# A change to a kernel

A Trainium2 kernel in Tile. Each change is traced through the code before it is run; then its result is given, and at the end why.

## The inputs

From the reference program:

~~~python
D_MODEL = 1024
BATCH = 1
SEQ = 512
DEPTH = 1
GRID_W = 64
CTX_LEN = 256
D_INNER = 2 * D_MODEL
HEAD_DIM = 64
N_HEADS = D_INNER // HEAD_DIM
N_GROUPS = 8
HPG = N_HEADS // N_GROUPS
D_STATE = 128
SSM_CONV = 4
SSM_PAD = (2, 1)
CHUNK = 128
D_CONF = D_MODEL
CONF_KERNEL = 31
CONF_PAD = (CONF_KERNEL // 2, CONF_KERNEL // 2)
EPS = 1e-6
GN = N_GROUPS * D_STATE
X_END = D_INNER
B_END = X_END + GN
C_END = B_END + GN
DT_END = C_END + 2 * N_HEADS
Z_END = DT_END + D_INNER
GLU_END = Z_END + 2 * D_CONF
CG_END = GLU_END + D_CONF
IN_COLS = CG_END + 2 * D_MODEL
kernel_name = 'hybrid_ssd_conformer_prefix_block'
_first_inputs = setup_inputs
_narrow_inputs = setup_inputs
~~~

The reference program's inputs, by name, type and shape:

~~~text
x: float32 [1, 512, 1024]
c: float32 [1, 1024]
ctx: float32 [1, 256, 1024]
c_ctx: float32 [1024]
w_mod: float32 [1, 1024, 3072]
b_mod: float32 [1, 3072]
norm_w: float32 [1, 1024]
w_in: float32 [1, 1024, 11328]
ssm_conv_w: float32 [1, 4, 4096]
ssm_conv_b: float32 [1, 4096]
dt_bias: float32 [1, 2, 32]
a_log: float32 [1, 2, 32]
d_skip: float32 [1, 32]
ssm_norm_w: float32 [1, 2048]
w_out_ssm: float32 [1, 2048, 1024]
conf_conv_w: float32 [1, 31, 1024]
conf_conv_b: float32 [1, 1024]
conf_ln_w: float32 [1, 1024]
conf_ln_b: float32 [1, 1024]
w_out_conf: float32 [1, 1024, 1024]
w_out: float32 [1, 1024, 1024]
final_norm_w: float32 [1024]
~~~

## The kernel

This version passes the check below. Parts that the changes do not touch are left out, as marked.

~~~python
from contextlib import ExitStack
import concourse.bass as bass
import concourse.tile as tile
from concourse import mybir
from concourse.masks import make_identity
from concourse._compat import with_exitstack
F32 = mybir.dt.float32
F32R = mybir.dt.float32r
AF = mybir.ActivationFunctionType
ALU = mybir.AluOpType
PSUM = bass.MemoryType.PSUM
DRAM = bass.MemoryType.DRAM
P = 128
D = 1024
KO = D // P
L = 512
LC = 256
LT = L + LC
NG = 8
R = 4
NCH = L // P
NCC = LC // P
EPS = 1e-6
GRID = 64
ROWS = L // GRID
TAPS = 31
UPAD = GRID + TAPS - 1
CW = L + LC + 6
CO = CW - 3
CX = L + 3
PACK = [
# ... lines 32 to 34 left out
OFF = {}
# ... lines 36 to 39 left out
NPACK = _o
OPEN = (("dt", 0), ("xs", 0), ("xs", 1))
LAB = 4
EARLY = {0: 0, 2: 1, 4: 2, 6: 3}
def block_order():
    order = [("dt", 0)]
    n2 = 0
    for g in range(NG):
        order += [("xs", 2 * g), ("xs", 2 * g + 1), ("B", g), ("C", g), ("z", 2 * g), ("z", 2 * g + 1)]
        if g in EARLY:
            order += [("gb", EARLY[g]), ("ga", EARLY[g])]
        else:
            order += [("g2", n2)]
            n2 += 1
    ne = len(EARLY)
    order += [("g2", n2), ("g2", n2 + 1)]
    n2 += 2
    for i in range(KO - ne):
        order += [("gb", ne + i), ("ga", ne + i), ("cg", 2 * i), ("cg", 2 * i + 1), ("g1", 2 * i), ("g1", 2 * i + 1)]
        if n2 + i < KO:
            order += [("g2", n2 + i)]
    for d in range(KO):
        order += [("ws0", d), ("mg", d), ("ws1", d)]
    for d in range(KO):
        order += [("wc", d), ("wo", d)]
    return order
ORDER = block_order()
@with_exitstack
def hybrid_block(ctx: ExitStack, tc: tile.TileContext, x, cx, pack, wmod, bgate, wall, fnw, out):
    nc = tc.nc
    V, S, T, G = nc.vector, nc.scalar, nc.tensor, nc.gpsimd
    const = ctx.enter_context(tc.tile_pool(name="const", bufs=1))
    dram = ctx.enter_context(tc.tile_pool(name="dram", bufs=1, space=DRAM))
    wpool = ctx.enter_context(tc.tile_pool(name="wpool", bufs=2))
    hx_stack = ExitStack()
    hpool = hx_stack.enter_context(tc.tile_pool(name="hpool", bufs=1, side="right"))
    pk = const.tile([P, NPACK], F32, name="pk")
    nc.sync.dma_start(out=pk, in_=pack)
    cwh = pk[:, OFF["confw"][0]:OFF["confw"][0] + OFF["confw"][1]].rearrange("p (k t) -> p k t", t=TAPS)
    V.tensor_scalar(cwh, cwh, 0.5, None, op0=ALU.mult)
    def pv(name):
        o, w = OFF[name]
        return pk[:, o:o + w]
    ident = const.tile([P, P], F32, name="ident")
    make_identity(nc, ident)
    tu = const.tile([P, P], F32, name="tu")
    tl = const.tile([P, P], F32, name="tl")
    ones = const.tile([P, P], F32, name="ones")
    G.memset(ones, 1.0)
    G.affine_select(out=tu, in_=ones, compare_op=ALU.is_ge, fill=0.0, base=0, pattern=[[1, P]], channel_multiplier=-1)
    G.affine_select(out=tl, in_=ones, compare_op=ALU.is_ge, fill=0.0, base=0, pattern=[[-1, P]], channel_multiplier=1)
    epsc = const.tile([P, 1], F32, name="epsc")
    G.memset(epsc, EPS)
    dtT = const.tile([P, 2, NCH + NCC, NG * R], F32, name="dtT")
    laN = const.tile([P, 2, NCH, NG * R], F32, name="laN")
    wend = const.tile([P, 2, NCH + NCC, NG * R], F32, name="wend")
    dec = const.tile([P, NCH - 1, 2, NG * R], F32, name="dec")
    ssq = const.tile([P, NG, NCH], F32, name="ssq")
    la_d = dram.tile([NCH, NG, 2 * R, P], F32, name="la_d")
    rs_d = dram.tile([NG, NCH, P], F32, name="rs_d")
    y_d = dram.tile([2 * NG, P, L], F32, name="y_d")
    cg_d = dram.tile([KO, P, L], F32, name="cg_d")
    cv_d = dram.tile([KO, P, L], F32, name="cv_d")
    m1d = dram.tile([KO, P, L], F32, name="m1_d")
    t2d = dram.tile([KO, P, L], F32, name="t2_d")
    scs = const.tile([P, KO, 2, 2], F32R, name="scs")
    wctr = [0]
    def follow(ins, prev):
        tc.add_manual_dep(ins.ins, prev.ins.name,
                          mybir.DependencyInfo(mybir.DependencyClass.NoSync, mybir.DependencyReason.DATA),
                          reason="activation table order")
    loaded = []
    def prefetch(pool=wpool, tag="raw", bufs=2, queue=nc.sync):
        i = wctr[0]
        wctr[0] += 1
        raw = pool.tile([P, KO * P], F32, name="raw", tag=tag, bufs=bufs)
        queue.dma_start(out=raw, in_=wall[i])
        loaded.append((ORDER[i], raw))
    def wraw(kind, idx, *where):
        if not loaded:
            prefetch(*where)
        what, raw = loaded.pop(0)
        assert what == (kind, idx), (what, kind, idx)
        return raw
    def wblock(kind, idx):
        raw = wraw(kind, idx).rearrange("p (k c) -> p k c", k=KO)
        hi = wpool.tile([P, KO, P], F32R, name="whi", tag="whi", bufs=3)
        lo = wpool.tile([P, KO, P], F32R, name="wlo", tag="wlo", bufs=3)
        with tc.high_priority():
            S.copy(hi, raw)
            V.tensor_sub(lo, raw, hi.bitcast(F32))
        return hi, lo
    def evac(dst, src):
        with tc.high_priority():
            S.copy(dst, src)
    def split(dst_hi, dst_lo, src):
        S.copy(dst_hi, src)
        V.tensor_sub(dst_lo, src, dst_hi.bitcast(F32))
    def log_exp_table(after):
        t = S.preload_act_table_set("natural_log_exp_and_others")
        follow(t, after)
        return t
    def rsqrt_small(pool, tag, v, scale, after=None):
        n = v.shape[1]
        m = pool.tile([P, n], F32, name=tag + "m", tag=tag + "m")
        V.tensor_scalar(m, v, scale, EPS, op0=ALU.mult, op1=ALU.add)
        r = pool.tile([P, n], F32, name=tag + "r", tag=tag + "r")
        i = S.activation(r, m, AF.Ln)
        if after is not None:
            follow(i, after)
        S.activation(r, r, AF.Exp, scale=-0.5)
        t = pool.tile([P, n], F32, name=tag + "t", tag=tag + "t")
        V.tensor_mul(t, r, r)
        V.tensor_mul(t, t, m)
        V.tensor_scalar(t, t, -0.5, 1.5, op0=ALU.mult, op1=ALU.add)
        V.tensor_mul(r, r, t)
        return r
    hx = [hpool.tile([P, KO, L], F32R, name=f"hx{i}") for i in range(2)]
    hc_stack = ExitStack()
    hcpool = hc_stack.enter_context(tc.tile_pool(name="hcpool", bufs=1, side="right"))
    hc = [hcpool.tile([P, KO, LC], F32R, name=f"hc{i}") for i in range(2)]
    pp = ctx.enter_context(tc.tile_pool(name="pp", bufs=1, space=PSUM, reuse_waits="tile"))
    pxt, pxn = ["px"], [0]
    def acc_tile():
        pxn[0] += 1
        tag = pxt[pxn[0] % len(pxt)]
        return pp.tile([P, L], F32, name="px", tag=tag, bufs=2 if tag == "px" else 1)
    taps, opened = [], {}
    def fill(n):
        while n > 0 and taps:
            try:
                next(taps[0])
                n -= 1
            except StopIteration:
                taps.pop(0)
    def conv_in(pool, pp, d):
        pb, _ = proj(pp, "gb", d)
        th = pool.tile([P, L], F32, name="th", tag="gt", bufs=GT[0])
# ... lines 178 to 181 left out
        up = pool.tile([P, ROWS, UPAD], F32, name="up", tag="up", bufs=2)
# ... lines 183 to 188 left out
    def conv_taps(pool, d, up, done):
        ac = [pool.tile([P, ROWS, GRID], F32, name=f"ac{i}", tag=f"ac{i}", bufs=AC[0]) for i in range(2)]
        S.activation(ac[0], up[:, :, 0:GRID], AF.Identity, scale=cwh[:, d, 0:1], bias=pv("confb")[:, d:d + 1])
        S.mul(ac[1], up[:, :, 1:1 + GRID], cwh[:, d, 1:2])
        for t in range(2, TAPS):
            a = ac[t % 2]
            V.scalar_tensor_tensor(out=a, in0=up[:, :, t:t + GRID], scalar=cwh[:, d, t:t + 1], in1=a, op0=ALU.mult, op1=ALU.add)
            if t % 2:
                yield
        V.tensor_add(ac[0], ac[0], ac[1])
        done(d, ac[0].rearrange("p r w -> p (r w)"))
    GT, AC = [1], [1]
    def proj(pool, kind, idx, with_ctx=False):
        if (kind, idx) in opened:
            return opened.pop((kind, idx))
        hi, lo = wblock(kind, idx)
        px = acc_tile()
        pc = None
        if with_ctx:
            pc = pool.tile([P, L], F32, name="pc", tag="pc", bufs=1)[:, 0:LC]
        for k in range(KO):
            first, last = k == 0, k == KO - 1
            T.matmul(px, hi[:, k, :], hx[0][:, k, :], start=first, stop=False)
            T.matmul(px, hi[:, k, :], hx[1][:, k, :], start=False, stop=False)
            if with_ctx:
                T.matmul(pc, hi[:, k, :], hc[0][:, k, :], start=first, stop=False)
                T.matmul(pc, hi[:, k, :], hc[1][:, k, :], start=False, stop=False)
            T.matmul(px, lo[:, k, :], hx[0][:, k, :], start=False, stop=last)
            if with_ctx:
                T.matmul(pc, lo[:, k, :], hc[0][:, k, :], start=False, stop=last)
        return px, pc
    with tc.tile_pool(name="st", bufs=1, reuse_waits="tile") as st:
        xt = st.tile([P, NCH, D], F32, name="xt")
        ct = st.tile([P, NCC, D], F32, name="ct")
        wms = []
        def load_mod(k):
            wm = st.tile([P, KO, 2 * P], F32, name="wm", tag="wm", bufs=4)
            nc.sync.dma_start(out=wm, in_=wmod[k].rearrange("p (k c) -> p k c", k=KO))
            wms.append(wm)
# ... lines 228 to 230 left out
        prefetch()
        load_mod(1)
        prefetch()
        nc.sync.dma_start(out=ct, in_=cx.rearrange("(t p) d -> p t d", p=P))
        load_mod(2)
        load_mod(3)
        sc = st.tile([P, KO, 2], F32, name="sc")
        table = S.activation(sc, pv("cT").rearrange("p (k two) -> p k two", two=2), AF.Silu)
        S.copy(scs[:, :, 0], sc)
        V.tensor_sub(scs[:, :, 1], sc, scs[:, :, 0].bitcast(F32))
        scf = st.tile([P, KO, 32], F32, name="scf")
        V.memset(scf, 0.0)
        V.tensor_copy(scf[:, :, 0:2], sc)
        sel = st.tile([P, 2], F32, name="sel")
        V.tensor_reduce(sel, ident.rearrange("p (j i) -> p i j", j=4)[:, 0:2, :], axis=mybir.AxisListType.X, op=ALU.add)
        table = log_exp_table(table)
        ss = st.tile([P, NCH + NCC], F32, name="ss")
        def square(t, src):
            if t % 2:
                junk = st.tile([P, D], F32, name="junkv", tag="junkv", bufs=1)
                V.scalar_tensor_tensor(out=junk, in0=src, scalar=1.0, in1=src, op0=ALU.mult, op1=ALU.mult, accum_out=ss[:, t:t + 1])
            else:
                junk = st.tile([P, D], F32, name="junk", tag="junk", bufs=1)
                S.activation(junk, src, AF.Square, accum_out=ss[:, t:t + 1])
        def normed(t, src, r):
            if t % 2:
                V.tensor_scalar(src, src, r, None, op0=ALU.mult)
            else:
                S.mul(src, src, r)
        for t in range(NCH):
            square(t, xt[:, t])
        rx = rsqrt_small(st, "rx", ss[:, 0:NCH], 1.0 / D, table)
        for t in range(NCH):
            normed(t, xt[:, t], rx[:, t:t + 1])
        for t in range(NCC):
            square(NCH + t, ct[:, t])
        rc = rsqrt_small(st, "rc", ss[:, NCH:], 1.0 / D, table)
        for t in range(NCC):
            normed(t, ct[:, t], rc[:, t:t + 1])
        grown = []
        for n, (kind, idx) in enumerate(OPEN):
            if n == 0:
                px = pp.tile([P, L], F32, name="px", tag="yd", bufs=1)
                two = pp.tile([P, 2, L], F32, name="pc2", tag="yo", bufs=1)
                pc = two[:, 0, 0:LC]
            else:
                px = acc_tile()
                pc = two[:, 1, 0:LC] if n == 2 else pp.tile([P, L], F32, name="pc", tag="pc", bufs=1)[:, 0:LC]
            opened[(kind, idx)] = (px, pc)
            grown.append((px, pc))
        parts = []
        for k in range(KO):
            wm = wms[k]
            mp = pp.tile([P, L], F32, name="mp", tag="m", bufs=2)
            for i in range(KO):
                j = i % 4
                T.matmul(mp[32 * j:32 * j + 32, 0:2 * P], scf[:, i], wm[:, i], start=(i < 4), stop=(i >= 4))
            if k + 4 < KO:
                load_mod(k + 4)
            ms = st.tile([P, 2 * P], F32, name="ms", tag="ms", bufs=2)
            V.tensor_copy(ms, mp[:, 0:2 * P])
            tp = mp[:, 2 * P:2 * P + 4].rearrange("p (s i) -> p s i", s=2)
            for s_ in range(2):
                T.matmul(tp[:, s_], ms[:, s_ * P:(s_ + 1) * P], sel, start=True, stop=True)
            md = st.tile([P, 2, 2], F32, name="md", tag="md", bufs=2)
            V.tensor_add(md, tp, pv("bmod").rearrange("p (s k) -> p s k", s=2)[:, :, k:k + 1].broadcast_to([P, 2, 2]))
            s1 = st.tile([P, 2], F32, name="s1", tag="s1", bufs=2)
            V.tensor_scalar(s1, md[:, 1], 1.0, pv("normw")[:, k:k + 1], op0=ALU.add, op1=ALU.mult)
            for which, srct, n, dst in ((0, xt, NCH, hx), (1, ct, NCC, hc)):
                hp = pp.tile([P, L], F32, name=f"hp{which}", tag="m", bufs=2)[:, 0:n * P]
                for t in range(n):
                    T.transpose(hp[:, t * P:(t + 1) * P], srct[:, t, k * P:(k + 1) * P], ident)
                hf = st.tile([P, n * P], F32, name=f"hf{which}", tag=f"hf{which}", bufs=2)
                if which:
                    V.tensor_scalar(hf, hp, s1[:, which:which + 1], md[:, 0, which:which + 1], op0=ALU.mult, op1=ALU.add)
                else:
                    S.activation(hf, hp, AF.Identity, scale=s1[:, which:which + 1], bias=md[:, 0, which:which + 1])
                split(dst[0][:, k, :], dst[1][:, k, :], hf)
                for n, (kind, idx) in enumerate(OPEN):
                    if n == len(parts):
                        parts.append(wblock(kind, idx))
                    hi, lo = parts[n]
                    into = grown[n][which]
                    first, last = k == 0, k == KO - 1
                    T.matmul(into, hi[:, k, :], dst[0][:, k, :], start=first, stop=False)
                    T.matmul(into, hi[:, k, :], dst[1][:, k, :], start=False, stop=False)
                    T.matmul(into, lo[:, k, :], dst[0][:, k, :], start=False, stop=last)
    if True:
        with tc.tile_pool(name="dtp", bufs=1, reuse_waits="tile") as dp:
            px, pc = proj(pp, "dt", 0, True)
            M2 = 64
            dr = dp.tile([M2, LT], F32, name="dr")
            S.activation(dr[:, 0:L], px[0:M2, :], AF.Identity, bias=pv("dtb")[0:M2, :])
            S.activation(dr[:, L:LT], pc[0:M2, :], AF.Identity, bias=pv("dtb")[0:M2, :])
            av = dp.tile([M2, 1], F32, name="av")
            S.activation(av, pv("alog")[0:M2, :], AF.Exp)
            na = dp.tile([M2, LT], F32, name="na")
            V.scalar_tensor_tensor(out=na, in0=dr, scalar=-1.0, in1=dr, op0=ALU.mult, op1=ALU.max)
            ee = dp.tile([M2, LT], F32, name="ee")
            S.activation(ee, na, AF.Exp, scale=-1.0)
            uu = dp.tile([M2, LT], F32, name="uu")
            V.tensor_scalar(uu, ee, 1.0, None, op0=ALU.add)
            lnu = dp.tile([M2, LT], F32, name="lnu")
# ... lines 334 to 336 left out
            dtv = dp.tile([M2, LT], F32, name="dtv")
            V.scalar_tensor_tensor(out=dtv, in0=dr, scalar=0.0, in1=lnu, op0=ALU.max, op1=ALU.add)
            da = dp.tile([M2, LT], F32, name="da")
            V.tensor_scalar(da, dtv, av, -1.0, op0=ALU.mult, op1=ALU.mult)
            daT = dp.tile([P, 2, NCH + NCC, NG * R], F32, name="daT")
            for src, dst in ((da, daT), (dtv, dtT)):
                tp = pp.tile([P, NCH + NCC, NG, 2, R], F32, name="tpd", tag="m", bufs=2)
# ... lines 344 to 347 left out
            sl = dp.tile([P, P], F32, name="sl")
            su = dp.tile([P, P], F32, name="su")
            V.tensor_sub(sl, ones, tu)
            V.tensor_sub(su, ones, tl)
            pl = pp.tile([P, 2, NCH, NG * R], F32, name="pl", tag="m", bufs=2)
# ... lines 353 to 355 left out
            lt = pp.tile([M2, L], F32, name="lt", tag="m", bufs=2)
            laP = dp.tile([P, NCH, NG, 2, R], F32, name="laP")
# ... lines 358 to 361 left out
            lts = dp.tile([M2, L], F32, name="lts")
            V.tensor_copy(lts, lt)
            nc.sync.dma_start(out=la_d.rearrange("c g j l -> (g j) c l"), in_=lts.rearrange("p (c l) -> p c l", l=P))
            pr = pp.tile([P, 2, NCH + NCC, NG * R], F32, name="pr", tag="m", bufs=2)
            T.matmul(pr[:, 0], sl, daT[:, 0], start=True, stop=True)
            T.matmul(pr[:, 1], su, daT[:, 1], start=True, stop=True)
            pt = pp.tile([P, 2, NCH + NCC, NG * R], F32, name="pt", tag="m", bufs=2)
# ... lines 369 to 377 left out
        with tc.tile_pool(name="sp", bufs=1, reuse_waits="tile") as sp:
            def conv(px, pc, j, name, bufs):
                n = L + 3 if pc is None else CW
                pad = sp.tile([P, CW], F32, name="pad", tag="pad", bufs=2)
# ... lines 382 to 390 left out
                acc = sp.tile([P, L if pc is None else CO], F32, name=name, tag=name, bufs=bufs)
# ... lines 392 to 398 left out
            def squares():
                while later:
                    g_, z_ = later.pop(0)
                    sq = pp.tile([P, NCH], F32, name="sq", tag="m", bufs=2)
                    V.tensor_add(z_[0], z_[0], z_[1])
                    for c in range(NCH):
                        T.matmul(sq[:, c:c + 1], z_[0][:, c * P:(c + 1) * P], ones[:, 0:1], start=True, stop=True)
                    V.tensor_copy(ssq[:, g_], sq)
            def gate2(n):
                px, _ = proj(pp, "g2", n)
                t2 = sp.tile([P, L], F32, name="t2", tag="gt", bufs=1)
                evac(t2, px)
                follow(S.activation(t2, t2, AF.Tanh, scale=0.5), last)
                nc.scalar.dma_start(out=t2d[n], in_=t2)
            for g in range(NG):
                h0 = g * R
                xs = []
                xtok = sp.tile([P, NCH + NCC, 2, P], F32, name="xtok", tag="xtok", bufs=2)
                btok = sp.tile([P, NCH + NCC, P], F32, name="btok", tag="btok", bufs=1)
                def tokens(a, dst):
                    tp = pp.tile([P, NCH, P], F32, name="tpx", tag="m", bufs=2)
                    for c in range(NCH):
                        T.transpose(tp[:, c], a[:, c * P:(c + 1) * P], ident)
                    S.copy(dst[0], tp)
                    tp = pp.tile([P, NCC, P], F32, name="tpc", tag="m", bufs=2)
                    for c in range(NCC):
                        T.transpose(tp[:, c], a[:, CX + c * P:CX + (c + 1) * P], ident)
                    S.copy(dst[1], tp)
# ... lines 427 to 434 left out
                el = sp.tile([P, 2, 2, L], F32, name="el", tag="el", bufs=1)
                es, las = [], []
                for c in range(NCH):
                    la = sp.tile([P, 2, R, P], F32, name="la", tag="la", bufs=LAB)
                    nc.sync.dma_start(out=la, in_=la_d[c, g].rearrange("j l -> (j l)").unsqueeze(0).broadcast_to([P, 2 * R * P]).rearrange("p (d r l) -> p d r l", d=2, r=R))
                    e = sp.tile([P, R, P], F32, name="e", tag="e", bufs=4)
# ... lines 441 to 458 left out
                for t in range(2):
                    px, _ = proj(pp, "z", 2 * g + t)
                    z = sp.tile([P, L], F32, name="z", tag="z", bufs=2)
# ... lines 462 to 471 left out
                def xw(c, d0, d1):
                    nd = d1 - d0
                    w = sp.tile([P, nd, R, 64], F32, name=f"xw{nd}", tag=f"xw{nd}", bufs=3 if nd == 1 else 2)
                    V.tensor_mul(
                        w,
                        xtok[:, c].rearrange("p t (h q) -> p (t h) q", h=2).unsqueeze(1).broadcast_to([P, nd, R, 64]),
                        wend[:, d0:d1, c, h0:h0 + R].unsqueeze(3).broadcast_to([P, nd, R, 64]))
                    return w
                sts = []
                cp = pp.tile([P, 2, R, 64], F32, name="cp", tag="m", bufs=2)
# ... lines 482 to 484 left out
                s0 = sp.tile([P, 2, R, 64], F32, name="s0", tag="st0", bufs=1)
                evac(s0, cp)
                sts.append(s0)
                for i in range(NCH - 1):
                    cp = pp.tile([P, 2, R, 64], F32, name="cp", tag="m", bufs=2)
                    for d, c in ((0, i), (1, NCH - 1 - i)):
                        w = xw(c, d, d + 1)
                        T.matmul(cp[:, d], btok[:, c], w[:, 0], start=True, stop=True)
                    sn = sp.tile([P, 2, R, 64], F32, name="sn", tag=f"st{i + 1}", bufs=1)
# ... lines 494 to 497 left out
                sps = pp.tile([P, NCH, P], F32, name="sps", tag="m", bufs=2)
                for c in range(NCH):
                    T.matmul(sps[:, c], bt[:, c * P:(c + 1) * P], cT[:, c * P:(c + 1) * P], start=True, stop=True)
                slm = sp.tile([P, NCH, P], F32, name="slm", tag="slm", bufs=1)
                sum_ = sp.tile([P, NCH, P], F32, name="sum_", tag="sum", bufs=1)
# ... lines 503 to 505 left out
                for c in range(NCH):
                    e = es[c]
                    tm = sp.tile([P, R, P], F32, name="tm", tag="tm", bufs=2)
# ... lines 509 to 515 left out
                for t in range(2):
                    yd = pp.tile([P, L], F32, name="yd", tag="yd", bufs=1)
# ... lines 518 to 522 left out
                    yo = pp.tile([P, 2, L], F32, name="yo", tag="yo", bufs=1)
                    for c in range(NCH):
                        cs = slice(c * P, (c + 1) * P)
                        for d in range(2):
                            i = c if d == 0 else NCH - 1 - c
                            T.matmul(yo[:, d, cs], sts[i][:, d, 2 * t:2 * t + 2].rearrange("p h q -> p (h q)"),
                                     cT[:, cs], start=True, stop=True)
                    y = sp.tile([P, L], F32, name="y", tag="y", bufs=2)
# ... lines 531 to 548 left out
        lnp = ln_stack.enter_context(tc.tile_pool(name="lnp", bufs=1, reuse_waits="tile"))
        ln = lnp.tile([P, NCH, D], F32, name="ln")
        bst = lnp.tile([P, NCH, 2, 6], F32, name="bst")
        ypool_stack = ExitStack()
        yp = ypool_stack.enter_context(tc.tile_pool(name="yp", bufs=1, reuse_waits="tile"))
        yhi = yp.tile([P, 2 * NG, L], F32R, name="yhi")
        ylo = yp.tile([P, 2 * NG, L], F32R, name="ylo")
        def gemm3(ps, d, rhi, rlo, between):
            i = 0
            for kind in ("ws0", "ws1"):
                hi, lo = wblock(kind, d)
                for k in range(KO):
                    T.matmul(ps, hi[:, k, :], rhi[:, i], start=(i == 0), stop=False)
                    T.matmul(ps, hi[:, k, :], rlo[:, i], start=False, stop=False)
                    T.matmul(ps, lo[:, k, :], rhi[:, i], start=False, stop=(i == 2 * KO - 1))
                    i += 1
                if kind == "ws0":
                    between()
        GT[0], AC[0] = 2, 2
        ready = []
        def to_tokens_all():
            while ready:
                to_tokens(*ready.pop(0))
        def to_tokens(d, a):
            tp = pp.tile([P, NCH, P], F32, name="tpl", tag="m", bufs=2)
            for t in range(NCH):
                T.transpose(tp[:, t], a[:, t * P:(t + 1) * P], ident)
            S.copy(ln[:, :, d * P:(d + 1) * P], tp)
            if d % 4 == 3:
                for t in range(NCH):
                    V.bn_stats(out=bst[:, t, d // 4], in_=ln[:, t, (d // 4) * 512:(d // 4 + 1) * 512])
        t1 = yp.tile([P, KO, L], F32, name="t1")
        ne = len(EARLY)
        for i in range(KO - ne):
            up, _ = conv_in(yp, pp, ne + i)
            taps.append(conv_taps(yp, ne + i, up, lambda d, a: ready.append((d, a))))
            if i == 0:
                    rs = rsqrt_small(yp, "rg", ssq.rearrange("p g c -> p (g c)"), 1.0 / 256)
                    tp = pp.tile([NG * NCH, P], F32, name="tpr", tag="m", bufs=2)
                    T.transpose(tp, rs, ident)
                    rsT = yp.tile([NG * NCH, P], F32, name="rsT")
                    V.tensor_copy(rsT, tp)
                    nc.sync.dma_start(out=rs_d.rearrange("g c l -> (g c) l"), in_=rsT)
                    for g in range(NG):
                        rb = yp.tile([P, L], F32, name="rb", tag="rb", bufs=2)
                        nc.scalar.dma_start(out=rb, in_=rs_d[g].rearrange("c l -> (c l)").unsqueeze(0).broadcast_to([P, L]))
                        for t in range(2):
                            jj = 2 * g + t
                            yl = yp.tile([P, L], F32, name="yl", tag="yl", bufs=2)
# ... lines 598 to 600 left out
            for k in (2 * i, 2 * i + 1):
                pg, _ = proj(pp, "cg", k)
                zc = yp.tile([P, L], F32, name="zc", tag="gt", bufs=GT[0])
# ... lines 604 to 610 left out
            if n2 + i < KO:
                pg, _ = proj(pp, "g2", n2 + i)
                t2 = yp.tile([P, L], F32, name="t2", tag="gt", bufs=GT[0])
                S.activation(t2, pg, AF.Tanh, scale=0.5)
                nc.scalar.dma_start(out=t2d[n2 + i], in_=t2)
            if i < ne:
                cr = yp.tile([P, L], F32, name="cr", tag="cr", bufs=1)
# ... lines 618 to 622 left out
        vp = ctx.enter_context(tc.tile_pool(name="vp", bufs=1, side="right", reuse_waits="tile"))
        vhi = vp.tile([P, KO, L], F32R, name="vhi")
        vlo = vp.tile([P, KO, L], F32R, name="vlo")
        gp = ctx.enter_context(tc.tile_pool(name="gp", bufs=1, side="right", reuse_waits="tile"))
        gb = gp.tile([P, 2, 512], F32, name="gb")
        gr = gp.tile([3, 2, 512], F32, name="gr")
        nc.scalar.dma_start(out=gr[2:3], in_=bgate.rearrange("o (n c) -> o n c", n=2))
        half = gp.tile([3, P], F32, name="half")
        G.memset(half, 0.5)
        gps = [pp.tile([2, 512], F32, name=f"gps{n}", tag="px", bufs=2) for n in range(2)]
        def gate(i):
            hi, lo = wblock("mg", i)
            for part in (hi, lo):
                for n in range(2):
                    T.matmul(gps[n], scs[:, i, :, 0], part[:, 4 * n:4 * n + 4].rearrange("p k c -> p (k c)"),
                             start=(i == 0 and part is hi), stop=(i == KO - 1 and part is lo))
        for d in range(KO):
            po = pp.tile([P, 2, L], F32, name="po", tag="yo", bufs=1)[:, 0] if d % 2 else pp.tile([P, L], F32, name="po", tag="yd", bufs=1)
            gemm3(po, d, yhi, ylo, lambda: gate(d))
            if d == 0:
                to_tokens_all()
                mv = yp.tile([P, NCH, 2], F32, name="mv")
# ... lines 645 to 649 left out
            if 2 <= d <= 5:
                for k in (2 * d - 4, 2 * d - 3):
                    zc = yp.tile([P, L], F32, name="zcl", tag="cr", bufs=1)
                    nc.scalar.dma_start(out=zc, in_=cg_d[k])
                    tp = pp.tile([P, NCH, P], F32, name="tpb", tag="m", bufs=2)
                    for t in range(NCH):
                        T.transpose(tp[:, t], ln[:, t, k * P:(k + 1) * P], ident)
                    sv = yp.tile([P, L], F32, name="sv", tag="gt", bufs=GT[0])
# ... lines 658 to 663 left out
        for n in range(2):
            V.tensor_copy(gr[0:2, n], gps[n])
            gbp = pp.tile([P, 512], F32, name="gbp", tag="m", bufs=2)
            T.matmul(gbp, half, gr[:, n], start=True, stop=True)
            V.tensor_copy(gb[:, n], gbp)
        ypool_stack.close()
        ln_stack.close()
    with tc.tile_pool(name="fp", bufs=1, reuse_waits="tile") as fp:
        fnb = fp.tile([P, D], F32, name="fnb")
        nc.scalar.dma_start(out=fnb, in_=fnw.broadcast_to([P, D]))
        wh = fp.tile([P, KO, D], F32R, name="wh")
        wl = fp.tile([P, KO, D], F32R, name="wl")
        mhi = fp.tile([P, KO, L], F32R, name="mhi")
        mlo = fp.tile([P, KO, L], F32R, name="mlo")
        for d in range(KO):
# ... lines 679 to 687 left out
            t2 = fp.tile([P, L], F32, name="t2", tag="t2", bufs=1)
            nc.scalar.dma_start(out=t2, in_=t2d[d])
            m1 = fp.tile([P, L], F32, name="m1b", tag="m1b", bufs=1)
            nc.scalar.dma_start(out=m1, in_=m1d[d])
            mg = fp.tile([P, L], F32, name="mg", tag="mg", bufs=1)
# ... lines 693 to 695 left out
        table = log_exp_table(last)
        for t in range(NCH):
            cs = slice(t * P, (t + 1) * P)
            xr = fp.tile([P, D], F32, name="xr", tag="xr", bufs=1)
            nc.scalar.dma_start(out=xr, in_=x[cs, :])
            o = fp.tile([P, D], F32, name="o", tag="o", bufs=2)
            parts = ((0, 512), (512, 512)) if t < NCH - 1 else ((0, 512), (512, 256), (768, 256))
            s2 = fp.tile([P, len(parts)], F32, name="s2", tag=f"s2{len(parts)}", bufs=2)
# ... lines 704 to 712 left out
            sm = fp.tile([P, 1], F32, name="sm", tag="sm", bufs=2)
# ... lines 714 to 724 left out
    xe, be, ce, de = 2048, 3072, 4096, 4160
# ... lines 726 to 730 left out
    def cols(w, i):
        return w[:, i * P:(i + 1) * P].reshape(KO, P, P).transpose(1, 0, 2).reshape(P, KO * P)
    for n, (kind, i) in enumerate(ORDER):
        if kind == "dt":
            wall[n] = cols(dtw, 0)
        elif kind in base:
            b = base[kind]
            wall[n] = cols(w_in[:, b + i * P:b + (i + 1) * P], 0)
        elif kind in ("ws0", "ws1"):
# ... lines 740 to 747 left out
    def chan(v):
        return v.reshape(-1, P).T
    def chan2(w):
        t, ch = w.shape
        return w.T.reshape(ch // P, P, t).transpose(1, 0, 2).reshape(P, -1)
    def small(v):
        p = v[0].reshape(2, 8, 4).transpose(1, 0, 2).reshape(64, 1)
        return np.concatenate([p, np.zeros((64, 1), v.dtype)], axis=0)
    cT = np.stack([chan(f["c"][0]), chan(f["c_ctx"])], axis=2).reshape(P, -1)
    parts = {
        "cT": cT, "normw": chan(f["norm_w"][0]), "convw": chan2(f["ssm_conv_w"][0]), "convb": chan(f["ssm_conv_b"][0]),
        "confw": chan2(f["conf_conv_w"][0]), "confb": chan(f["conf_conv_b"][0]), "lnw": chan(f["conf_ln_w"][0]),
        "lnb": chan(f["conf_ln_b"][0]), "snw": chan(f["ssm_norm_w"][0]), "dsk": chan(np.repeat(f["d_skip"][0], 64)),
        "bmod": chan(f["b_mod"][0][:2 * D]), "dtb": small(f["dt_bias"]), "alog": small(f["a_log"]),
    }
    pack = np.concatenate([parts[n] for n, _ in PACK], axis=1)
    wm = f["w_mod"][0]
# ... lines 765 to 769 left out
def kernel(**inputs):
# ... lines 771 to 775 left out
    args = [nc.dram_tensor(f"in_{k}", a.shape, mybir.dt.from_np(a.dtype), kind="ExternalInput").ap()
            for k, a in arrays.items()]
    o = nc.dram_tensor("out_0", (L, D), F32, kind="ExternalOutput").ap()
# ... lines 779 to 783 left out
~~~

## The check

Each version is built for the chip and then run in the instruction-level simulator with its race detector on. The run must end, and the outputs must be finite and agree with the reference within bounds. A version can fail by a data race, a semaphore race, a deadlock, NaN or inf, wrong values, a read of memory that it has not written, or a refusal by the build. The simulator fills memory that was never written with NaN and refuses most reads of bytes that still belong to an earlier tile. Tile gives a tile its slot at its first write; tiles of one tag take their slots in the order in which the code first writes them, while other ready work may be reordered; a deadlock over slots is found when the kernel is built. The race detector takes semaphore waits and drains, with what follows from them, as order. Queue order serves between TensorE's matmuls and transposes, except in the row-tile case below; on another engine it does not order a compute instruction's write after an earlier compute instruction's read, whatever the distance. It also counts as data races, when nothing orders them, two engines on one PSUM bank and 32-partition quadrant, reads included; two matmuls from different row tiles of one tiling mode into one bank and quadrant; and two Pool instructions in which different Q7 cores both read or both write the same 16 partitions, the cores being counted from each operand's start partition. A wait on an engine's compute instruction covers its earlier compute instructions. Most reads of SBUF or PSUM bytes last written under another tensor's name are refused, padding included.

## Change 1, to the kernel above

~~~diff
--- before.py
+++ after.py
@@ -25,6 +25,7 @@
 ROWS = L // GRID
 TAPS = 31
 UPAD = GRID + TAPS - 1
+LPAD, RPAD = 48, 56
 CW = L + LC + 6
 CO = CW - 3
 CX = L + 3
@@ -38,7 +39,6 @@
     OFF[_n] = (_o, _w)
     _o += _w
 NPACK = _o
-OPEN = (("dt", 0), ("xs", 0), ("xs", 1))
 LAB = 4
 EARLY = {0: 0, 2: 1, 4: 2, 6: 3}
 def block_order():
@@ -70,7 +70,8 @@
     V, S, T, G = nc.vector, nc.scalar, nc.tensor, nc.gpsimd
     const = ctx.enter_context(tc.tile_pool(name="const", bufs=1))
     dram = ctx.enter_context(tc.tile_pool(name="dram", bufs=1, space=DRAM))
-    wpool = ctx.enter_context(tc.tile_pool(name="wpool", bufs=2))
+    rpad = ctx.enter_context(tc.tile_pool(name="rpool", bufs=1, side="right")).tile([P, RPAD], F32, name="rpad")
+    G.memset(rpad[:, 0:1], 0.0)
     hx_stack = ExitStack()
     hpool = hx_stack.enter_context(tc.tile_pool(name="hpool", bufs=1, side="right"))
     pk = const.tile([P, NPACK], F32, name="pk")
@@ -102,7 +103,10 @@
     cv_d = dram.tile([KO, P, L], F32, name="cv_d")
     m1d = dram.tile([KO, P, L], F32, name="m1_d")
     t2d = dram.tile([KO, P, L], F32, name="t2_d")
-    scs = const.tile([P, KO, 2, 2], F32R, name="scs")
+    scg = const.tile([P, KO], F32, name="scg")
+    lpad = const.tile([P, LPAD], F32, name="lpad")
+    G.memset(lpad[:, 0:1], 0.0)
+    wpool = ctx.enter_context(tc.tile_pool(name="wpool", bufs=2))
     wctr = [0]
     def follow(ins, prev):
         tc.add_manual_dep(ins.ins, prev.ins.name,
@@ -122,6 +126,13 @@
         assert what == (kind, idx), (what, kind, idx)
         return raw
     def wblock(kind, idx):
+        if kind == "dt":
+            raw = wraw(kind, idx).rearrange("p (k c) -> p k c", k=KO)[:, :, 0:64]
+            both = wpool.tile([P, KO, P], F32R, name="whi", tag="whi", bufs=3)
+            with tc.high_priority():
+                S.copy(both[:, :, 0:64], raw)
+                V.tensor_sub(both[:, :, 64:128], raw, both[:, :, 0:64].bitcast(F32))
+            return both, None
         raw = wraw(kind, idx).rearrange("p (k c) -> p k c", k=KO)
         hi = wpool.tile([P, KO, P], F32R, name="whi", tag="whi", bufs=3)
         lo = wpool.tile([P, KO, P], F32R, name="wlo", tag="wlo", bufs=3)
@@ -198,6 +209,18 @@
         V.tensor_add(ac[0], ac[0], ac[1])
         done(d, ac[0].rearrange("p r w -> p (r w)"))
     GT, AC = [1], [1]
+    def products(px, pc, hi, lo, k):
+        first, last = k == 0, k == KO - 1
+        ins = [T.matmul(px, hi[:, k, :], hx[0][:, k, :], start=first, stop=False),
+               T.matmul(px, hi[:, k, :], hx[1][:, k, :], start=False, stop=last and lo is None)]
+        if pc is not None:
+            ins += [T.matmul(pc, hi[:, k, :], hc[0][:, k, :], start=first, stop=False),
+                    T.matmul(pc, hi[:, k, :], hc[1][:, k, :], start=False, stop=last and lo is None)]
+        if lo is not None:
+            ins.append(T.matmul(px, lo[:, k, :], hx[0][:, k, :], start=False, stop=last))
+            if pc is not None:
+                ins.append(T.matmul(pc, lo[:, k, :], hc[0][:, k, :], start=False, stop=last))
+        return ins
     def proj(pool, kind, idx, with_ctx=False):
         if (kind, idx) in opened:
             return opened.pop((kind, idx))
@@ -207,37 +230,29 @@
         if with_ctx:
             pc = pool.tile([P, L], F32, name="pc", tag="pc", bufs=1)[:, 0:LC]
         for k in range(KO):
-            first, last = k == 0, k == KO - 1
-            T.matmul(px, hi[:, k, :], hx[0][:, k, :], start=first, stop=False)
-            T.matmul(px, hi[:, k, :], hx[1][:, k, :], start=False, stop=False)
-            if with_ctx:
-                T.matmul(pc, hi[:, k, :], hc[0][:, k, :], start=first, stop=False)
-                T.matmul(pc, hi[:, k, :], hc[1][:, k, :], start=False, stop=False)
-            T.matmul(px, lo[:, k, :], hx[0][:, k, :], start=False, stop=last)
-            if with_ctx:
-                T.matmul(pc, lo[:, k, :], hc[0][:, k, :], start=False, stop=last)
+            products(px, pc, hi, lo, k)
         return px, pc
     with tc.tile_pool(name="st", bufs=1, reuse_waits="tile") as st:
         xt = st.tile([P, NCH, D], F32, name="xt")
         ct = st.tile([P, NCC, D], F32, name="ct")
         wms = []
         def load_mod(k):
-            wm = st.tile([P, KO, 2 * P], F32, name="wm", tag="wm", bufs=4)
+            wm = st.tile([P, KO, 2 * P], F32, name="wm", tag="wm", bufs=KO)
             nc.sync.dma_start(out=wm, in_=wmod[k].rearrange("p (k c) -> p k c", k=KO))
             wms.append(wm)
         for t in range(NCH):
             nc.sync.dma_start(out=xt[:, t], in_=x[t * P:(t + 1) * P, :])
         load_mod(0)
-        prefetch()
+        nc.sync.dma_start(out=ct, in_=cx.rearrange("(t p) d -> p t d", p=P))
         load_mod(1)
         prefetch()
-        nc.sync.dma_start(out=ct, in_=cx.rearrange("(t p) d -> p t d", p=P))
         load_mod(2)
-        load_mod(3)
+        prefetch()
+        for k in range(3, KO):
+            load_mod(k)
         sc = st.tile([P, KO, 2], F32, name="sc")
         table = S.activation(sc, pv("cT").rearrange("p (k two) -> p k two", two=2), AF.Silu)
-        S.copy(scs[:, :, 0], sc)
-        V.tensor_sub(scs[:, :, 1], sc, scs[:, :, 0].bitcast(F32))
+        V.tensor_copy(scg, sc[:, :, 0])
         scf = st.tile([P, KO, 32], F32, name="scf")
         V.memset(scf, 0.0)
         V.tensor_copy(scf[:, :, 0:2], sc)
@@ -257,71 +272,88 @@
                 V.tensor_scalar(src, src, r, None, op0=ALU.mult)
             else:
                 S.mul(src, src, r)
-        for t in range(NCH):
-            square(t, xt[:, t])
-        rx = rsqrt_small(st, "rx", ss[:, 0:NCH], 1.0 / D, table)
-        for t in range(NCH):
-            normed(t, xt[:, t], rx[:, t:t + 1])
-        for t in range(NCC):
-            square(NCH + t, ct[:, t])
-        rc = rsqrt_small(st, "rc", ss[:, NCH:], 1.0 / D, table)
-        for t in range(NCC):
-            normed(t, ct[:, t], rc[:, t:t + 1])
-        grown = []
-        for n, (kind, idx) in enumerate(OPEN):
-            if n == 0:
-                px = pp.tile([P, L], F32, name="px", tag="yd", bufs=1)
-                two = pp.tile([P, 2, L], F32, name="pc2", tag="yo", bufs=1)
-                pc = two[:, 0, 0:LC]
-            else:
-                px = acc_tile()
-                pc = two[:, 1, 0:LC] if n == 2 else pp.tile([P, L], F32, name="pc", tag="pc", bufs=1)[:, 0:LC]
-            opened[(kind, idx)] = (px, pc)
-            grown.append((px, pc))
-        parts = []
-        for k in range(KO):
-            wm = wms[k]
+        with tc.high_priority():
+            for t in range(NCH):
+                square(t, xt[:, t])
+            rx = rsqrt_small(st, "rx", ss[:, 0:NCH], 1.0 / D, table)
+            for t in range(NCH):
+                normed(t, xt[:, t], rx[:, t:t + 1])
+            for t in range(NCC):
+                square(NCH + t, ct[:, t])
+            rc = rsqrt_small(st, "rc", ss[:, NCH:], 1.0 / D, table)
+            for t in range(NCC):
+                normed(t, ct[:, t], rc[:, t:t + 1])
+        tail = [None]
+        def chain(ins):
+            if tail[0] is not None:
+                follow(ins, tail[0])
+            tail[0] = ins
+        dtx = pp.tile([P, L], F32, name="px", tag="yd", bufs=1)
+        dtc = pp.tile([P, 2, L], F32, name="pc", tag="yo", bufs=1)[:, 0, 0:LC]
+        xsx = acc_tile()
+        xsc = pp.tile([P, L], F32, name="pc", tag="pc", bufs=1)[:, 0:LC]
+        opened[("dt", 0)], opened[("xs", 0)] = (dtx, dtc), (xsx, xsc)
+        mods = {}
+        def sums(k):
             mp = pp.tile([P, L], F32, name="mp", tag="m", bufs=2)
             for i in range(KO):
                 j = i % 4
-                T.matmul(mp[32 * j:32 * j + 32, 0:2 * P], scf[:, i], wm[:, i], start=(i < 4), stop=(i >= 4))
-            if k + 4 < KO:
-                load_mod(k + 4)
+                chain(T.matmul(mp[32 * j:32 * j + 32, 0:2 * P], scf[:, i], wms[k][:, i], start=(i < 4), stop=(i >= 4)))
             ms = st.tile([P, 2 * P], F32, name="ms", tag="ms", bufs=2)
             V.tensor_copy(ms, mp[:, 0:2 * P])
-            tp = mp[:, 2 * P:2 * P + 4].rearrange("p (s i) -> p s i", s=2)
+            mods[k] = mp[:, 2 * P:2 * P + 4].rearrange("p (s i) -> p s i", s=2), ms
+        def tokens_of(k):
+            hp = []
+            for which, srct, n in ((0, xt, NCH), (1, ct, NCC)):
+                h_ = pp.tile([P, L], F32, name=f"hp{which}", tag=("px", "m")[which], bufs=2)[:, 0:n * P]
+                for t in range(n):
+                    chain(T.transpose(h_[:, t * P:(t + 1) * P], srct[:, t, k * P:(k + 1) * P], ident))
+                hp.append(h_)
+            return hp
+        def modulated(k, hp):
+            tp, ms = mods.pop(k)
             for s_ in range(2):
-                T.matmul(tp[:, s_], ms[:, s_ * P:(s_ + 1) * P], sel, start=True, stop=True)
+                chain(T.matmul(tp[:, s_], ms[:, s_ * P:(s_ + 1) * P], sel, start=True, stop=True))
             md = st.tile([P, 2, 2], F32, name="md", tag="md", bufs=2)
             V.tensor_add(md, tp, pv("bmod").rearrange("p (s k) -> p s k", s=2)[:, :, k:k + 1].broadcast_to([P, 2, 2]))
             s1 = st.tile([P, 2], F32, name="s1", tag="s1", bufs=2)
             V.tensor_scalar(s1, md[:, 1], 1.0, pv("normw")[:, k:k + 1], op0=ALU.add, op1=ALU.mult)
-            for which, srct, n, dst in ((0, xt, NCH, hx), (1, ct, NCC, hc)):
-                hp = pp.tile([P, L], F32, name=f"hp{which}", tag="m", bufs=2)[:, 0:n * P]
-                for t in range(n):
-                    T.transpose(hp[:, t * P:(t + 1) * P], srct[:, t, k * P:(k + 1) * P], ident)
+            for which, n, dst in ((0, NCH, hx), (1, NCC, hc)):
                 hf = st.tile([P, n * P], F32, name=f"hf{which}", tag=f"hf{which}", bufs=2)
                 if which:
-                    V.tensor_scalar(hf, hp, s1[:, which:which + 1], md[:, 0, which:which + 1], op0=ALU.mult, op1=ALU.add)
+                    V.tensor_scalar(hf, hp[which], s1[:, which:which + 1], md[:, 0, which:which + 1], op0=ALU.mult, op1=ALU.add)
                 else:
-                    S.activation(hf, hp, AF.Identity, scale=s1[:, which:which + 1], bias=md[:, 0, which:which + 1])
+                    S.activation(hf, hp[which], AF.Identity, scale=s1[:, which:which + 1], bias=md[:, 0, which:which + 1])
                 split(dst[0][:, k, :], dst[1][:, k, :], hf)
-                for n, (kind, idx) in enumerate(OPEN):
-                    if n == len(parts):
-                        parts.append(wblock(kind, idx))
-                    hi, lo = parts[n]
-                    into = grown[n][which]
-                    first, last = k == 0, k == KO - 1
-                    T.matmul(into, hi[:, k, :], dst[0][:, k, :], start=first, stop=False)
-                    T.matmul(into, hi[:, k, :], dst[1][:, k, :], start=False, stop=False)
-                    T.matmul(into, lo[:, k, :], dst[0][:, k, :], start=False, stop=last)
+        parts = []
+        def grow(k):
+            if not parts:
+                parts.extend([(wblock("dt", 0), dtx, dtc), (wblock("xs", 0), xsx, xsc)])
+            for (hi, lo), into_x, into_c in parts:
+                for ins in products(into_x, into_c, hi, lo, k):
+                    chain(ins)
+        sums(0)
+        sums(1)
+        with tc.high_priority():
+            modulated(0, tokens_of(0))
+        for k in range(KO):
+            if k + 2 < KO:
+                sums(k + 2)
+            if k + 1 < KO:
+                modulated(k + 1, tokens_of(k + 1))
+            grow(k)
+            if k == 0:
+                prefetch()
     if True:
         with tc.tile_pool(name="dtp", bufs=1, reuse_waits="tile") as dp:
             px, pc = proj(pp, "dt", 0, True)
             M2 = 64
             dr = dp.tile([M2, LT], F32, name="dr")
-            S.activation(dr[:, 0:L], px[0:M2, :], AF.Identity, bias=pv("dtb")[0:M2, :])
-            S.activation(dr[:, L:LT], pc[0:M2, :], AF.Identity, bias=pv("dtb")[0:M2, :])
+            dl = dp.tile([M2, LT], F32, name="dl")
+            S.copy(dl[:, 0:L], px[M2:P, :])
+            S.copy(dl[:, L:LT], pc[M2:P, :])
+            V.scalar_tensor_tensor(out=dr[:, 0:L], in0=px[0:M2, :], scalar=pv("dtb")[0:M2, :], in1=dl[:, 0:L], op0=ALU.add, op1=ALU.add)
+            V.scalar_tensor_tensor(out=dr[:, L:LT], in0=pc[0:M2, :], scalar=pv("dtb")[0:M2, :], in1=dl[:, L:LT], op0=ALU.add, op1=ALU.add)
             av = dp.tile([M2, 1], F32, name="av")
             S.activation(av, pv("alog")[0:M2, :], AF.Exp)
             na = dp.tile([M2, LT], F32, name="na")
@@ -478,7 +510,7 @@
                         wend[:, d0:d1, c, h0:h0 + R].unsqueeze(3).broadcast_to([P, nd, R, 64]))
                     return w
                 sts = []
-                cp = pp.tile([P, 2, R, 64], F32, name="cp", tag="m", bufs=2)
+                cp = pp.tile([P, 2, L], F32, name="cp", tag="yo", bufs=1)[:, 0].rearrange("p (d r q) -> p d r q", d=2, r=R)
                 for i in range(NCC):
                     w = xw(NCH + i, 0, 2)
                     T.matmul(cp, btok[:, NCH + i], w, start=(i == 0), stop=(i == NCC - 1))
@@ -548,7 +580,7 @@
         ln_stack = ExitStack()
         lnp = ln_stack.enter_context(tc.tile_pool(name="lnp", bufs=1, reuse_waits="tile"))
         ln = lnp.tile([P, NCH, D], F32, name="ln")
-        bst = lnp.tile([P, NCH, 2, 6], F32, name="bst")
+        bst = lnp.tile([P, 128], F32, name="bst")[:, 0:NCH * 12].rearrange("p (t h s) -> p t h s", h=2, s=6)
         ypool_stack = ExitStack()
         yp = ypool_stack.enter_context(tc.tile_pool(name="yp", bufs=1, reuse_waits="tile"))
         yhi = yp.tile([P, 2 * NG, L], F32R, name="yhi")
@@ -625,17 +657,13 @@
         vlo = vp.tile([P, KO, L], F32R, name="vlo")
         gp = ctx.enter_context(tc.tile_pool(name="gp", bufs=1, side="right", reuse_waits="tile"))
         gb = gp.tile([P, 2, 512], F32, name="gb")
-        gr = gp.tile([3, 2, 512], F32, name="gr")
-        nc.scalar.dma_start(out=gr[2:3], in_=bgate.rearrange("o (n c) -> o n c", n=2))
-        half = gp.tile([3, P], F32, name="half")
-        G.memset(half, 0.5)
-        gps = [pp.tile([2, 512], F32, name=f"gps{n}", tag="px", bufs=2) for n in range(2)]
+        ga = gp.tile([P, 2, 512], F32, name="ga")
+        G.memset(ga, 0.0)
+        nc.scalar.dma_start(out=ga[0:1], in_=bgate.rearrange("o (n c) -> o n c", n=2))
         def gate(i):
-            hi, lo = wblock("mg", i)
-            for part in (hi, lo):
-                for n in range(2):
-                    T.matmul(gps[n], scs[:, i, :, 0], part[:, 4 * n:4 * n + 4].rearrange("p k c -> p (k c)"),
-                             start=(i == 0 and part is hi), stop=(i == KO - 1 and part is lo))
+            raw = wraw("mg", i)
+            V.scalar_tensor_tensor(out=ga.rearrange("p n c -> p (n c)"), in0=raw, scalar=scg[:, i:i + 1],
+                                   in1=ga.rearrange("p n c -> p (n c)"), op0=ALU.mult, op1=ALU.add)
         for d in range(KO):
             po = pp.tile([P, 2, L], F32, name="po", tag="yo", bufs=1)[:, 0] if d % 2 else pp.tile([P, L], F32, name="po", tag="yd", bufs=1)
             gemm3(po, d, yhi, ylo, lambda: gate(d))
@@ -649,7 +677,7 @@
                     V.tensor_scalar(ln[:, t], ln[:, t], mv[:, t, 0:1], rl[:, t:t + 1], op0=ALU.subtract, op1=ALU.mult)
             if 2 <= d <= 5:
                 for k in (2 * d - 4, 2 * d - 3):
-                    zc = yp.tile([P, L], F32, name="zcl", tag="cr", bufs=1)
+                    zc = yp.tile([P, L], F32, name="zcl", tag="yl", bufs=2)
                     nc.scalar.dma_start(out=zc, in_=cg_d[k])
                     tp = pp.tile([P, NCH, P], F32, name="tpb", tag="m", bufs=2)
                     for t in range(NCH):
@@ -662,19 +690,17 @@
                 V.scalar_tensor_tensor(out=t1[:, d], in0=t1[:, d], scalar=1.0, in1=po, op0=ALU.add, op1=ALU.mult)
             nc.scalar.dma_start(out=m1d[d], in_=t1[:, d])
         for n in range(2):
-            V.tensor_copy(gr[0:2, n], gps[n])
             gbp = pp.tile([P, 512], F32, name="gbp", tag="m", bufs=2)
-            T.matmul(gbp, half, gr[:, n], start=True, stop=True)
-            V.tensor_copy(gb[:, n], gbp)
+            T.matmul(gbp, ones, ga[:, n], start=True, stop=True)
+            V.tensor_scalar(gb[:, n], gbp, 0.5, None, op0=ALU.mult)
         ypool_stack.close()
         ln_stack.close()
     with tc.tile_pool(name="fp", bufs=1, reuse_waits="tile") as fp:
-        fnb = fp.tile([P, D], F32, name="fnb")
-        nc.scalar.dma_start(out=fnb, in_=fnw.broadcast_to([P, D]))
         wh = fp.tile([P, KO, D], F32R, name="wh")
         wl = fp.tile([P, KO, D], F32R, name="wl")
         mhi = fp.tile([P, KO, L], F32R, name="mhi")
         mlo = fp.tile([P, KO, L], F32R, name="mlo")
+        fnb = fp.tile([P, D], F32, name="fnb")
         for d in range(KO):
             po = acc_tile()
             hi, lo = wblock("wc", d)
@@ -685,14 +711,16 @@
                 T.matmul(po, hi[:, k, :], vhi[:, k], start=(k == 0), stop=False)
                 T.matmul(po, hi[:, k, :], vlo[:, k], start=False, stop=False)
                 T.matmul(po, lo[:, k, :], vhi[:, k], start=False, stop=(k == KO - 1))
-            t2 = fp.tile([P, L], F32, name="t2", tag="t2", bufs=1)
+            t2 = fp.tile([P, L], F32, name="t2", tag="t2", bufs=2)
             nc.scalar.dma_start(out=t2, in_=t2d[d])
             m1 = fp.tile([P, L], F32, name="m1b", tag="m1b", bufs=1)
             nc.scalar.dma_start(out=m1, in_=m1d[d])
-            mg = fp.tile([P, L], F32, name="mg", tag="mg", bufs=1)
+            mg = t2
             V.scalar_tensor_tensor(out=mg, in0=t2, scalar=1.0, in1=po, op0=ALU.add, op1=ALU.mult)
             V.tensor_add(mg, mg, m1)
             split(mhi[:, d], mlo[:, d], mg)
+            if d == 4:
+                nc.sync.dma_start(out=fnb, in_=fnw.broadcast_to([P, D]))
         table = log_exp_table(last)
         for t in range(NCH):
             cs = slice(t * P, (t + 1) * P)
@@ -700,7 +728,7 @@
             nc.scalar.dma_start(out=xr, in_=x[cs, :])
             o = fp.tile([P, D], F32, name="o", tag="o", bufs=2)
             parts = ((0, 512), (512, 512)) if t < NCH - 1 else ((0, 512), (512, 256), (768, 256))
-            s2 = fp.tile([P, len(parts)], F32, name="s2", tag=f"s2{len(parts)}", bufs=2)
+            s2 = fp.tile([P, 3], F32, name="s2", tag="s2", bufs=2)[:, 0:len(parts)]
             for n, (c0, cn) in enumerate(parts):
                 ns = slice(c0, c0 + cn)
                 po = acc_tile()[:, 0:cn]
~~~

### Trace

**Step 1. The hunks in order.**
- `LPAD, RPAD` are added and `OPEN` is removed.
- A right-side pool `rpool` with `rpad` (224 B) comes in, and `wpool` is created later.
- `scs` becomes `scg` [P, 8]. `lpad` (192 B) is new.
- `wblock("dt")` packs high and low halves into one `whi` tile and returns `(both, None)`.
- `products` replaces the matmul body of `proj`.
- `wm` goes from 4 to 8 buffers. The DMA order and the prefetches change.
- The norm code is wrapped in `high_priority`.
- The growing loop is split into `sums`, `tokens_of`, `modulated` and `grow`. All their PE instructions are linked by `chain`. PSUM tags `m`, `px`, `pc`, `yd` and `yo` are involved.
- The dt stage adds `dl` and sums two partition halves.
- `cp` for the context moves to tag `yo`. `bst` is padded. The gate is accumulated on VectorE into `ga`. `zcl` uses tag `yl`.
- In `fp`, `fnb` moves, `t2` gets two buffers, `mg` aliases it, and `s2` has one tag.

**Step 2. Pads and const.** `rpad[:, 0:1]` and `lpad[:, 0:1]` are written and nothing printed reads either tile. `scg` is written by `V.tensor_copy(scg, sc[:, :, 0])` before `gate` reads it. No hazard here.

**Step 3. Space in the `st` phase.** Const is about 9.3 KB and `rpad` 224 B. `hpool` is 32768 B, `hcpool` 16384 B, and `wpool` 8192 + 12288 + 12288 = 32768 B. `st` holds `xt` 16384, `ct` 8192, `wm` 8 × 8192 = 65536, the two junk tiles 8192, `hf` 6144, `ms` 2048 and `scf` 1024, with a few hundred bytes of small tiles. The sum is about 199 KB, against about 208 KiB. The larger `wm` fits with more than 5 KiB to spare.

**Step 4. Weight order.** The two prefetches load `ORDER[0]` (`dt`) and `ORDER[1]` (`xs`, 0). `grow(0)` pops both, in that order. The `prefetch()` after `grow(0)` loads (`xs`, 1) into a `raw` slot whose readers, `S.copy` and `V.tensor_sub`, are already in the code. The assertion in `wraw` holds for these three.

**Step 5. `dt` block.** `both[:, :, 0:64]` and `both[:, :, 64:128]` are both written, so all 128 stationary columns have data. With `lo is None` the stop falls on the second product. Output rows 64 to 127 hold the low part, and `S.copy(dl[:, 0:L], px[M2:P, :])` brings them to partitions 0 to 63. The additions then take one PSUM tensor and one SBUF tensor, within the one-PSUM-input rule for VectorE. The values come out right.

**Step 6. PSUM total.** `px` 2, `m` 2, `yd` 1, `yo` 2 and `pc` 1 make 8 banks, which is exactly the eight 2 KiB banks the Trainium skill's PSUM page gives.

**Step 7. Tag `px` in the new loop.** First writes are in the order `hp0(0)`, `hp0(1)`, `xsx` (in `grow(0)`), `hp0(2)`, and so on. `xsx` stays live to the end of the loop. One slot remains for the later `hp0` tiles, and each is freed by its `S.activation(hf, hp[which], ...)`. With slots taken from a free pool this can proceed, one tile at a time.

**Step 8. Tag `m`, first trip.** The calls before the loop are `sums(0)`, `sums(1)`, then `modulated(0, tokens_of(0))`.
- `sums(0)` does `mp = pp.tile(..., tag="m", bufs=2)` and writes it with eight chained matmuls. That takes slot 1 of 2.
- It also stores `mods[k] = mp[:, 2 * P:2 * P + 4]...`, a view of the same tile for later use.
- `sums(1)` takes slot 2 of 2 in the same way.
- The argument `tokens_of(0)` is evaluated before the body of `modulated`. For `which = 1` the tag is `("px", "m")[which]`, so `hp1(0)` is a third tile of tag `m`, first written by its chained transpose.

Which of the two slots can be free at that point? The copy into `ms` is not the last access of `mp0`. In `modulated(0)`, `T.matmul(tp[:, s_], ...)` writes columns 256 to 259 of `mp0`, and `V.tensor_add(md, tp, ...)` reads them. So `mp0` is released only after that add. `mp1` is used in the same way by `modulated(1)`, which is later still.

**Step 9. Could the scheduler bring the `tp` matmul forward?** Without an edge, the matmul needs only `ms`, `sel` and `mp0`, and it could run before the transposes. The code closes that route. Each transpose is `chain(T.transpose(...))` and each `tp` matmul is `chain(T.matmul(tp...))`, and `chain` calls `follow(ins, tail[0])`, an ordering edge to the preceding PE instruction of the chain. The edges run: `mp0` matmuls, `mp1` matmuls, `hp0(0)` transposes, `hp1(0)` transposes, `tp(0)` matmuls.

This gives a cycle. The first transpose of `hp1(0)` waits for a slot of `m`. The slot of `mp0` waits for the add into `md(0)`. That add waits for the `tp(0)` matmuls. Those matmuls may not go before the `hp1(0)` transposes. The slot of `mp1` waits for `tp(1)`, which lies further down the same chain. `high_priority` changes rank among ready instructions and frees no slot.

**Step 10. Comparison with the removed loop.** There, `mp` was written, `tp` and `md` were done, and only then were `hp0` and `hp1` taken from tag `m`. At most two tiles were needed at once. `sums` was one step behind nothing, so no third tile met two live ones. The look-ahead of two in the new code keeps `mp(k+1)` and `mp(k+2)` live while `hp1(k+1)` asks for a slot. At `k = 0` in the loop the same shortage would return: `mp1` and `mp2` are live and `hp1(1)` is wanted before `tp(1)`. It is no accident of the prologue alone.

**Step 11. Remaining places, briefly.** `cp` in `yo` is evacuated into `s0`, so its slot frees before the `yo` tile of that group. `ga` is zeroed in full, its row 0 is then overwritten by the DMA, and Tile orders both with the additions. `ones` as stationary operand sums the partitions, and the factor 0.5 is kept. `mg = t2` writes in place from an equally placed input. `fnb` is written at `d == 4`, before the last stage. `zcl` in tag `yl` has the same [P, L] shape. In `conv`, `conv_in`, `kernel` and the layout code the omitted lines decide nothing found here.

**Step 12. Weighing.** The cycle of step 9 rests on printed lines alone and holds on every schedule, because both slots of `m` are live and the release sits behind the waiting instruction in a forced order. It is met while the kernel is being built, before any value is computed. No other place traced gives a fault. The forecast is a deadlock over the slots of tag `m`.

Verdict before the run: it deadlocks (chance of passing: 4 in 100).

### Result

The version deadlocked.

~~~text
DeadlockException: Deadlock detected!
Tile hp1_221 (needed by I-222, InstMatmult from kernel.py::310) is waiting for a slot of tag 'm' of pool 'pp' (bufs=2); all of that tag's slots are held by mp_194, mp_205.
Tile whi_768 (needed by I-770, InstTensorCopy from kernel.py::140) is waiting for a slot of tag 'whi' (without tag= or offset=, a tile's tag is its name) of pool 'wpool' (bufs=3); all of that tag's slots are held by whi_271, whi_274, whi_645.
Tile raw_907 (needed by I-908, InstDMACopy from kernel.py::120) is waiting for a slot of tag 'raw' (without tag= or offset=, a tile's tag is its name) of pool 'wpool' (bufs=2); all of that tag's slots are held by raw_766, raw_844.
If the tiles on a line above must be live at the same time, raise bufs= for their tag or give some of them another tag.
  line 807, in kernel: with tile.TileContext(nc) as tc:
~~~

## Trying a fix

Steps 8 and 9 found this fault: `hp1_221` is the third `m` tile, and `mp_194` and `mp_205` are `mp0` and `mp1`. The `whi` and `raw` lines follow from the stalled chain. `hp1` needs a bank outside `m`; half of `dtc`'s `yo` tile is idle.

~~~diff
--- before.py
+++ after.py
@@ -290,5 +290,6 @@
             tail[0] = ins
         dtx = pp.tile([P, L], F32, name="px", tag="yd", bufs=1)
-        dtc = pp.tile([P, 2, L], F32, name="pc", tag="yo", bufs=1)[:, 0, 0:LC]
+        two = pp.tile([P, 2, L], F32, name="pc", tag="yo", bufs=1)
+        dtc = two[:, 0, 0:LC]
         xsx = acc_tile()
         xsc = pp.tile([P, L], F32, name="pc", tag="pc", bufs=1)[:, 0:LC]
@@ -306,5 +307,5 @@
             hp = []
             for which, srct, n in ((0, xt, NCH), (1, ct, NCC)):
-                h_ = pp.tile([P, L], F32, name=f"hp{which}", tag=("px", "m")[which], bufs=2)[:, 0:n * P]
+                h_ = two[:, 1, 0:LC] if which else pp.tile([P, L], F32, name="hp0", tag="px", bufs=2)[:, 0:n * P]
                 for t in range(n):
                     chain(T.transpose(h_[:, t * P:(t + 1) * P], srct[:, t, k * P:(k + 1) * P], ident))
~~~

Tag `m` now holds only two look-ahead `mp` tiles, and `mp(k)` is released by `modulated(k)` before `sums(k + 2)`. The PSUM total stays at 8 banks. `hp1` becomes single-buffered: its next transposes wait for the read into `hf1`, which depends on earlier chain members only. It sits in another bank than `dtc`. The remaining risk is a second fault that the deadlock hid, such as SBUF space or the many other hunks. Chance of passing: 80 in 100.

The patched version passed the check.

The run confirms that the cycle over tag `m` is gone and that the `whi` and `raw` waits went with it; the patched version was not run on a chip. The patch cures the fault with the look-ahead and 8 banks kept. It gives up any overlap of `hp1(k + 1)` transposes with the read of `hp1(k)`. A bank outside `m` is not the only way out, as the try put it: by the same count, chaining the `tp` matmuls ahead of the `hp1` transposes would also let `mp` be released first. The hunks for the gate, `dl` and `fnb` passed together, and no run tested them singly.

## Why change 1 failed

A tile takes its slot at its first write, a stated rule of the check, and keeps it until its last access; the order of the chain comes from the code. A first write therefore deadlocks when, in a forced order, it comes before the release of every slot of its tag. Before the change the `tp` matmuls and the add came ahead of both `hp` tiles, so `mp` could be released first.

The trace in hindsight. The forecast was right. Steps 8 and 9 decided it, and both hold. Recounted, the tiles that step 3 counts come to about 198956 B without its few hundred bytes of small tiles, against about 208 KiB, and step 6 gives 2 + 2 + 1 + 2 + 1 = 8 banks. The clause of step 10 about `sums` does not fit the removed loop, which had no `sums` and wrote `mp` in the trip that used it; the comparison does not rest on that clause. The failing run settles that the scheduler found no way around the chain. It left steps 5 and 11 untested, since no program was built; the patched version ran with those hunks unchanged and passed, which bears out both for the check.

To carry over. When instructions are tied into one forced order, as with a loop's look-ahead here, count the live tiles of each tag at every first write. Where they fill its slots, check that the last access of at least one of them neither sits later in that order nor depends on an instruction that does; a call's arguments run before its body.
